# A change to a kernel

A Trainium2 kernel in Tile for eight cores. Each change is traced through the code before it is run; then its result is given, and at the end why.

## The inputs

From the reference program:

~~~python
D_MODEL = 1024
BATCH = 1
SEQ = 2048
DEPTH = 1
CHUNK = 64
N_BRANCH = 4
BRANCH = D_MODEL // N_BRANCH
D_MIX = N_BRANCH * BRANCH
EPS = 1e-6
CONV_A_WIDTH = 3
CONV_A_GROUPS = 4
GLA_HEADS = 4
GLA_DK = BRANCH // 2
GLA_DV = BRANCH
GLA_GATE_RANK = 16
GLA_TAU = 16.0
POOL_WINDOWS = (2, 4, 8, 16)
POOL_GROUP = BRANCH // len(POOL_WINDOWS)
SSD_HEAD_DIM = 64
SSD_HEADS = BRANCH // SSD_HEAD_DIM
SSD_GROUPS = 2
SSD_STATE = 128
SSD_CONV = 4
SSD_XBC = BRANCH + 2 * SSD_GROUPS * SSD_STATE
PROJ_SPLITS = (BRANCH, BRANCH, BRANCH, BRANCH,
               GLA_DK, GLA_DK, GLA_DV, GLA_GATE_RANK, GLA_DV,
               BRANCH, BRANCH,
               BRANCH, SSD_XBC, SSD_HEADS)
D_PROJ = sum(PROJ_SPLITS)
kernel_name = 'hybrid_parallel_conv_gla_pool_ssd'
_first_inputs = setup_float32
_narrow_inputs = setup_float32
~~~

The reference program's inputs, by name, type and shape, before any split over the cores:

~~~text
x: bfloat16 [1, 2048, 1024]
norm_w: bfloat16 [1, 1024]
w_in: bfloat16 [1, 1024, 3348]
conv_a_w: bfloat16 [1, 3, 256]
gla_gate_w: bfloat16 [1, 16, 128]
gla_gate_b: bfloat16 [1, 128]
gla_norm_w: bfloat16 [1, 64]
pool_w: bfloat16 [1, 4, 64, 64]
pool_scale: bfloat16 [1, 256]
ssd_conv_w: bfloat16 [1, 4, 768]
ssd_conv_b: bfloat16 [1, 768]
ssd_dt_bias: bfloat16 [1, 4]
ssd_a_log: bfloat16 [1, 4]
ssd_d: bfloat16 [1, 4]
ssd_norm_w: bfloat16 [1, 256]
w_out: bfloat16 [1, 1024, 1024]
final_norm_w: bfloat16 [1024]
~~~

## The kernel

This version passes the check below. Parts that the changes do not touch are left out, as marked.

~~~python
import ml_dtypes
import numpy as np
import concourse.bass as bass
import concourse.tile as tile
from concourse import mybir
from concourse.libnrt import CoreAddress, get_dma_mask_from_physical
from concourse.replica_groups import logical_to_physical_core_id
F32 = mybir.dt.float32
BF16 = mybir.dt.bfloat16
ACT = mybir.ActivationFunctionType
ALU = mybir.AluOpType
ENG = mybir.EngineType
EPS = 1e-6
T = 256
HALO = 16
TW = T + HALO
KT = 8
GROUPS = [list(range(8))]
WINS = (2, 4, 8, 16)
C_AH, C_AB, C_AC, C_AZ = 0, 256, 512, 768
C_Q, C_K, C_V, C_LR = 1024, 1152, 1280, 1536
C_GZ, C_PU, C_PZ, C_SZ = 1552, 1808, 2064, 2320
C_XBC, C_DT = 2576, 3344
V_NORM, V_SC, V_SB = 0, 8, 32
V_CA, V_PS, V_SN, V_GN = 0, 6, 8, 10
def input_shard_spec():
    return {}
# ... lines 28 to 30 left out
    same = (p[:, None] // 64) == (p[None, :] // 64)
# ... lines 32 to 54 left out
def kernel(tc: tile.TileContext, ins: dict, outs: list) -> None:
# ... lines 56 to 58 left out
    w_in = ins["w_in"][0].rearrange("(k p) c -> p k c", p=128)
    w_out = ins["w_out"][0].rearrange("(k p) c -> p k c", p=128)
# ... lines 61 to 64 left out
    with ExitStack() as st:
# ... lines 66 to 68 left out
        def sb(shape, name, dt=BF16):
            return wp.tile(shape, dt, name=name)
        def psum(shape, name):
            n = int(np.prod(shape[1:]))
            t = pp.tile([128, 512], F32, tag="bank", name=name)
            v = t[: shape[0], :n]
            if len(shape) == 3:
                v = v.rearrange("p (a b) -> p a b", a=shape[1])
            return v
# ... lines 78 to 87 left out
        per = sb([128, percore.shape[2]], "per", F32)
# ... lines 89 to 99 left out
        ident, uch, ufull = (cb[:, 128 * i:128 * (i + 1)] for i in range(3))
# ... lines 101 to 110 left out
        nc.gpsimd.dma_start(out=stB[V_GN:V_GN + 1, :].rearrange("o (r c) -> o r c", r=2),
                            in_=ins["gla_norm_w"][0:1, :].unsqueeze(1).broadcast_to([1, 2, 64]))
        def wload(dst, src, c0, c1, parts, eng=nc.sync):
            step = KT // parts
            for i in range(parts):
                s = slice(i * step, (i + 1) * step)
                eng.dma_start(out=dst[:, s, :], in_=src[:, s, c0:c1])
        wc = sb([128, KT, 256], "wc")
        wq = sb([128, KT, 532], "wq")
        wx = sb([128, 2, KT, 256], "wx")
        wz = sb([128, 2, KT, 512], "wz")
        wa = sb([128, KT, 1024], "wa")
        wo = sb([128, KT, 1024], "wo")
        nc.sync.dma_start(out=wq[:, :, 528:532], in_=w_in[:, :, C_DT:C_DT + 4])
        wload(wq[:, :, 0:528], w_in, C_Q, C_GZ, 2)
        wload(wx[:, 0], w_in, C_XBC, C_XBC + 256, 1)
        wload(wx[:, 1], w_in, C_XBC + 256, C_XBC + 512, 1)
        wload(wc, w_in, C_XBC + 512, C_DT, 1)
        for h in range(2):
            wload(wz[:, h], w_in, C_GZ + 512 * h, C_GZ + 512 * h + 512, 1)
        wload(wa, w_in, 0, 1024, 2)
        def warm_up(n, name):
            ps = psum([128, 512], name)
            for _ in range(n):
                nc.tensor.matmul(ps, lhsT=warm[:, 0:128], rhs=warm[:], start=True, stop=True)
        warm_up(8, "warm0")
        epst = sb([128, 1], "epst", F32)
# ... lines 138 to 144 left out
        lrT = sb([128, T], "lrT")
        nc.vector.memset(lrT[:], 0.0)
        nc.vector.memset(lrT[32:33, :], 1.0)
        nc.vector.memset(lrT[64:65, :], -1.0)
        Fp = sb([128, 16, 5], "Fp", F32)
        nc.vector.memset(Fp[:], 1.0)
        ext = sb([128, 168], "ex", F32)
        nc.vector.memset(ext[:], 0.0)
        ex = ext[:, 0:160].bitcast(BF16)
        junk = sb([128, 1024], "junk")
        fin = [sb([128, 1024], f"fin{a}") for a in range(2)]
        ss = sb([128, 3], "ss", F32)
        nc.scalar.activation(junk[:], xm[:, 0, :], ACT.Square, accum_out=ss[:, 0:1])
        pvp = pp.tile([128, 512], F32, tag="bank", name="pvp")[:, :].bitcast(BF16)
        nc.tensor.transpose(pvp[:, 0:38], stA[0:38, :], ident[:38, :38])
        warm_up(8, "warm1")
        nc.vector.scalar_tensor_tensor(fin[1][:], xm[:, 1, :], 1.0, xm[:, 1, :], ALU.mult, ALU.mult,
                                       accum_out=ss[:, 1:2])
        pv = sb([128, 38], "pv", F32)
        nc.vector.tensor_copy(pv[:], pvp[:, 0:38])
        nc.scalar.activation(junk[:], xh[:], ACT.Square, accum_out=ss[:, 2:3])
        rstd = sb([128, 3], "rstd", F32)
        nc.scalar.activation(rstd[:], ss[:], ACT.Ln, bias=epst[:], scale=1.0 / 1024)
        nc.scalar.activation(rstd[:], rstd[:], ACT.Exp, scale=-0.5)
        dg = sb([128, 3, 128], "dg")
        nc.vector.tensor_scalar(dg[:, 0, :], ident, rstd[:, 0:1], None, ALU.mult)
# ... lines 171 to 175 left out
        for k in range(KT):
            ps = psum([128, TW], f"xTp{k}")
            ks = slice(128 * k, 128 * k + 128)
            for a in range(2):
                o = HALO + 128 * a
                nc.tensor.matmul(ps[:, o:o + 128], lhsT=xm[:, a, ks], rhs=dg[:, a, :], start=True, stop=True)
            nc.tensor.matmul(ps[:, 0:HALO], lhsT=xh[:, ks], rhs=dg[:, 2, 0:HALO], start=True, stop=True)
            if k % 2 == 0:
                nc.vector.tensor_scalar(xT[:, k, :], ps, pv[:, k:k + 1], None, ALU.mult)
            else:
                nc.scalar.activation(xT[:, k, :], ps, ACT.Copy, scale=pv[:, k:k + 1])
        def proj(wt, c0, name, halo=0):
            ps = psum([128, T + halo], name)
            for k in range(KT):
                nc.tensor.matmul(ps, lhsT=wt[:, k, c0:c0 + 128], rhs=xT[:, k, HALO - halo:],
                                 start=(k == 0), stop=(k == KT - 1))
            return ps
        dsk = sb([128, 4], "dsk")
        nc.gpsimd.dma_start(out=dsk[:], in_=ins["ssd_d"][0:1, :].broadcast_to([128, 4]))
        pw = sb([128, 2, 128], "pw")
        nc.gpsimd.memset(pw[:], 0.0)
        for o in range(2):
            nc.gpsimd.dma_start(out=pw[64 * o:64 * o + 64, :, 64 * o:64 * o + 64],
                                in_=ins["pool_w"][0].rearrange("(i o) c d -> o c i d", o=2)[o])
        bd = sb([128, 4, 256], "bd")
        nc.gpsimd.memset(bd[:], 0.0)
        fnw = sb([128, 1024], "fnw")
        nc.gpsimd.dma_start(out=fnw[:], in_=ins["final_norm_w"][None, :].broadcast_to([128, 1024]))
        uT = sb([128, 6, T + 4], "uT")
        cvT = sb([128, 4, T], "cvT")
        acc = sb([128, 2, T], "acc", F32)
        CT = sb([128, 2, T], "CT")
        dgs = sb([128, 4, 2, 128], "dgs")
        for j in range(4):
            nc.gpsimd.tensor_tensor(dgs[:, j], ident.unsqueeze(1).broadcast_to([128, 2, 128]),
                                    pv[:, V_SC + 6 * j + 4:V_SC + 6 * j + 6].unsqueeze(2).broadcast_to([128, 2, 128]), ALU.mult)
        def tap(i, j):
            return pv[:, V_SC + 6 * j + i:V_SC + 6 * j + i + 1]
        def xbc(i):
            wt, c0 = (wx[:, i // 2], 128 * (i % 2)) if i < 4 else (wc, 128 * (i - 4))
            nc.scalar.copy(uT[:, i, :], proj(wt, c0, f"xbc{i}", halo=4))
        def conv(*steps):
            for i, j in steps:
                if j == 0:
                    nc.vector.tensor_scalar(acc[:, i % 2], uT[:, i, 1:1 + T], tap(i, 0), pv[:, V_SB + i:V_SB + i + 1], ALU.mult, ALU.add)
                else:
                    dst = cvT[:, i, :] if j == 3 else acc[:, i % 2]
                    nc.vector.scalar_tensor_tensor(dst, uT[:, i, 1 + j:1 + j + T], tap(i, j), acc[:, i % 2], ALU.mult, ALU.add)
        kv = sb([128, 2, 404], "kv")
        def kv_block(a):
            ps = psum([128, 404], f"kv{a}")
            o = HALO + 128 * a
            for k in range(KT):
                nc.tensor.matmul(ps, lhsT=xT[:, k, o:o + 128], rhs=wq[:, k, 128:532],
                                 start=(k == 0), stop=(k == KT - 1))
            nc.scalar.copy(kv[:, a, :], ps)
# ... lines 232 to 234 left out
        lrp = pp.tile([128, 512], F32, tag="bank", name="lrp")[:, :].bitcast(BF16)
# ... lines 236 to 246 left out
        L = psum([128, 2, 132], "L")
# ... lines 248 to 262 left out
        X = sb([128, 2, 8, 4], "X")
# ... lines 264 to 268 left out
        G = psum([128, 312], "G")
# ... lines 270 to 272 left out
        for a in range(2):
            nc.tensor.matmul(Gr[:, a, :], lhsT=uch, rhs=la[:, a, :], start=True, stop=True)
        nc.tensor.matmul(Ge[:, 0, :], lhsT=ufull, rhs=la[:, 0, 128:132], start=True, stop=False)
        nc.tensor.matmul(Ge[:, 0, :], lhsT=ones[:], rhs=la[:, 1, 128:132], start=False, stop=True)
        nc.tensor.matmul(Ge[:, 1, :], lhsT=ufull, rhs=la[:, 1, 128:132], start=True, stop=True)
        for a in range(2):
            nc.tensor.matmul(Gt[:, :, 4], lhsT=la[:, a, 0:128], rhs=ind[:, a, :], start=(a == 0), stop=(a == 1))
        for a in range(2):
            nc.tensor.matmul(Gt[:, :, 0:4], lhsT=ones[:], rhs=X[:, a], start=(a == 0), stop=(a == 1))
        eg = sb([128, 312], "eg", F32)
        nc.scalar.activation(eg[:], G, ACT.Exp, scale=1.0 / 16)
        er = eg[:, 0:264].rearrange("p (a c) -> p a c", a=2)
        ee = eg[:, 264:272].rearrange("p (a h) -> p a h", a=2)
        DP = eg[:, 272:312].rearrange("p (c g) -> p c g", c=8)
        D, P = DP[:, 0:4], DP[:, 4:8]
        nc.scalar.preload_act_table_set("silu_and_others")
        conv((2, 0), (3, 0), (2, 1), (3, 1))
        xbc(5)
        ws = sb([128, 2, 2, 4], "ws", F32)
        nc.vector.scalar_tensor_tensor(ws[:, 1], ee, -1.0, lsd[:], ALU.mult, ALU.mult)
        nc.vector.scalar_tensor_tensor(ws[:, 0], er[:, :, 128:132], -1.0, lsd[:], ALU.mult, ALU.mult)
        nc.vector.tensor_copy(ext[:, 160:165], P[:, 3, :])
        kdec = sb([128, 2, 128], "kdec")
        nc.vector.tensor_tensor(kdec[:], kv[:, :, 0:128], er[:, :, 0:128], ALU.mult)
        us = []
        def pool_u(i):
            u = sb([128, TW], f"u{i}")
            nc.scalar.copy(u[:], proj(wz[:, 0], C_PU - C_GZ + 128 * i, f"pu{i}", halo=HALO))
            us.append(u)
        conv((2, 2), (3, 2), (2, 3), (3, 3))
        qT = sb([128, T], "qT")
        nc.scalar.activation(qT[:], proj(wq, 0, "q"), ACT.Copy, scale=32 ** -0.5)
        xsB = sb([128, 2, 512], "xsB")
        xw = sb([128, 2, 2, 256], "xw")
        def weigh(i, a):
            nc.vector.tensor_tensor(xw[:, i, a].rearrange("p (h q) -> p h q", h=4),
                                    xsB[:, a, 0:256].rearrange("p (h q) -> p h q", h=4),
                                    ws[:, i, a].unsqueeze(2).broadcast_to([128, 4, 64]), ALU.mult)
        Lc = sb([128, 4, 5, 64], "Lc", F32)
        def chain(c):
            if c == 0:
                nc.vector.tensor_copy(Lc[:, 0, 4, :], gu[0][:, 0, :])
            else:
                nc.vector.scalar_tensor_tensor(Lc[:, c, 4, :], Lc[:, c - 1, 4, :], D[:, c, 4:5], gu[c % 2][:, c // 2, :],
                                               ALU.mult, ALU.add)
            if c == 3:
                nc.vector.tensor_copy(ex[:, 256:320], Lc[:, 3, 4, :])
        zg = sb([128, 2, T], "zg")
        zs = sb([128, 2, T], "zs")
        pzs = sb([128, 2, T], "pzs")
        def gate(dst, h, c0, i):
            nc.scalar.activation(dst[:, i, :], proj(wz[:, h], c0 - C_GZ - 512 * h + 128 * i, f"z{c0}_{i}"), ACT.Silu)
        pool_u(0)
        gu = [psum([128, 2, 64], f"gu{c}") for c in range(2)]
        for cc in range(2):
            r = slice(64 * cc, 64 * cc + 64)
            for b in range(2):
                for h in range(4):
                    nc.tensor.matmul(gu[cc][32 * h:32 * h + 32, b, :], lhsT=kdec[r, b, 32 * h:32 * h + 32],
                                     rhs=kv[r, b, 128 + 64 * h:192 + 64 * h], start=True, stop=True,
                                     tile_position=(64 * cc, 32 * h))
        pool_u(1)
        for a in range(2):
            ps = pp.tile([128, 512], F32, tag="bank", name=f"cv{a}")[:, :].bitcast(BF16)[:, 0:512]
            for i in range(4):
                nc.tensor.transpose(ps[:, 128 * i:128 * i + 128], cvT[:, i, 128 * a:128 * a + 128], ident)
            nc.scalar.activation(xsB[:, a, :], ps, ACT.Silu)
        chain(0)
        chain(1)
        weigh(1, 0)
        chain(2)
        weigh(1, 1)
        chain(3)
        gate(zg, 0, C_GZ, 0)
        gate(zg, 0, C_GZ, 1)
        Ep = psum([128, 256], "Ep")
        for g in range(2):
            for a in range(2):
                nc.tensor.matmul(Ep[:, 128 * g:128 * g + 128], lhsT=xsB[:, a, 256 + 128 * g:384 + 128 * g],
                                 rhs=xw[:, 1, a, 128 * g:128 * g + 128], start=(a == 0), stop=(a == 1))
        nc.vector.tensor_copy(ex[:, 0:256], Ep)
        exgt = sb([128, 8, 168], "exg", F32)
        exg = exgt[:].bitcast(BF16)
        with tc.collective(replica_groups=GROUPS, shared_outs=[exgt[:]], sems=1) as cc_:
            (recv,) = cc_.sems
            inc = cc_.remote_dma_broadcast_einops(exgt[:], ext[:], remote_sem=recv, repeat="R p f -> S p R f")
            cc_.wait_inc(recv, inc, acquire=[exgt[:]])
        mixT = sb([128, KT, T], "mixT")
        for a in range(2):
            weigh(0, a)
        for g in range(2):
            ps = psum([128, T], f"cc{g}")
            for j in range(4):
                nc.tensor.matmul(ps, lhsT=dgs[:, j, g, :], rhs=uT[:, 4 + g, 1 + j:1 + j + T],
                                 start=(j == 0), stop=(j == 3))
            nc.scalar.activation(CT[:, g, :], ps, ACT.Silu, bias=pv[:, V_SB + 4 + g:V_SB + 5 + g])
        wload(wo, w_out, 0, 1024, 2, nc.scalar)
        gate(zs, 1, C_SZ, 0)
        cur = sb([128, 2, TW], "cur")
        pwa = sb([128, 2, 128], "pwa")
        pwn = sb([128, 2, 128], "pwn")
        for i in range(2):
            for g in range(2):
                pr_ = slice(64 * g, 64 * g + 64)
                nc.vector.tensor_scalar(pwa[pr_, i, :], pw[pr_, i, :], 1.0 / WINS[2 * i + g], None, ALU.mult)
        nc.vector.tensor_scalar(pwn[:], pw[:], -1.0, None, ALU.mult)
        def windows(i):
            eng = nc.gpsimd
            u = us[i]
            s2 = sb([128, TW], f"s2{i}", F32)
            eng.tensor_tensor(s2[:, 1:], u[:, 1:], u[:, :-1], ALU.add)
            src, lo = s2, 1
            for n, sh in enumerate([] if i == 0 else [2, 4]):
                nxt = sb([128, TW], f"s{i}_{n}", F32)
                eng.tensor_tensor(nxt[:, lo + sh:], src[:, lo + sh:], src[:, lo:TW - sh], ALU.add)
                src, lo = nxt, lo + sh
            sh = (2, 8)[i]
            eng.tensor_copy(cur[0:64, i, HALO:], src[0:64, HALO:])
            eng.tensor_tensor(cur[64:, i, HALO:], src[64:, HALO:], src[64:, HALO - sh:TW - sh], ALU.add)
            eng.tensor_tensor(cur[:, i, HALO:2 * HALO], cur[:, i, HALO:2 * HALO], per[:, 1 + 16 * i:17 + 16 * i], ALU.mult)
        su = [psum([128, 2, 256], f"su{c}") for c in range(2)]
        for cc in range(2):
            r = slice(64 * cc, 64 * cc + 64)
            for a in range(2):
                for g in range(2):
                    nc.tensor.matmul(su[cc][:, a, 128 * g:128 * g + 128], lhsT=xsB[r, a, 256 + 128 * g:384 + 128 * g],
                                     rhs=xw[r, 0, a, 128 * g:128 * g + 128], start=True, stop=True,
                                     tile_position=(64 * cc, 0))
        tl = sb([128, 256], "tl", F32)
        t4 = tl[:].rearrange("p (h q) -> p h q", h=4)
        for c in range(4):
            sc = su[c % 2][:, c // 2, :].rearrange("p (h q) -> p h q", h=4)
            if c == 0:
                nc.vector.tensor_copy(Lc[:, 0, 0:4, :], sc)
            else:
                nc.vector.tensor_tensor(t4, Lc[:, c - 1, 0:4, :], D[:, c, 0:4].unsqueeze(2).broadcast_to([128, 4, 64]), ALU.mult)
                nc.vector.tensor_tensor(Lc[:, c, 0:4, :], t4, sc, ALU.add)
        S = sb([128, 320], "S", F32)
        def incoming():
            nc.vector.tensor_tensor(Fp[:, 0:8, :], exgt[:, :, 160:165],
                                    per[:, 41:49].unsqueeze(2).broadcast_to([128, 8, 5]), ALU.max)
            f1 = sb([128, 15, 5], "f1", F32)
            nc.vector.tensor_tensor(f1[:], Fp[:, 0:15, :], Fp[:, 1:16, :], ALU.mult)
            f2 = sb([128, 13, 5], "f2", F32)
            nc.vector.tensor_tensor(f2[:], f1[:, 0:13, :], f1[:, 2:15, :], ALU.mult)
            cf = sb([128, 8, 5], "cf", F32)
            nc.vector.tensor_tensor(cf[:], f2[:, 1:9, :], f2[:, 5:13, :], ALU.mult)
            nc.vector.tensor_tensor(cf[:], cf[:], per[:, 33:41].unsqueeze(2).broadcast_to([128, 8, 5]), ALU.mult)
            pr = sb([128, 7, 5, 64], "pr")
            for eng, r0, r1 in ((nc.gpsimd, 4, 7), (nc.vector, 0, 4)):
                eng.tensor_tensor(pr[:, r0:r1], exg[:, r0:r1, 0:320].rearrange("p r (g q) -> p r g q", g=5),
                                  cf[:, r0:r1, :].unsqueeze(3).broadcast_to([128, r1 - r0, 5, 64]), ALU.mult)
            prf = pr[:].rearrange("p r g q -> p r (g q)")
            s2 = sb([128, 2, 320], "t2s", F32)
            nc.vector.tensor_tensor(s2[:], prf[:, 0:2], prf[:, 2:4], ALU.add)
            s3 = sb([128, 320], "t3s", F32)
            nc.gpsimd.tensor_tensor(s3[:], prf[:, 4], prf[:, 5], ALU.add)
            nc.gpsimd.tensor_tensor(s3[:], s3[:], prf[:, 6], ALU.add)
            nc.vector.tensor_tensor(s2[:, 0], s2[:, 0], s2[:, 1], ALU.add)
            nc.vector.tensor_tensor(S[:], s2[:, 0], s3[:], ALU.add)
        Sb = sb([128, 4, 256], "Sb")
        tmp = sb([128, 4, 5, 64], "tmp", F32)
        def states(a):
            c = slice(2 * a, 2 * a + 2)
            nc.vector.tensor_tensor(tmp[:, c], S[:].rearrange("p (g q) -> p g q", g=5).unsqueeze(1).broadcast_to([128, 2, 5, 64]),
                                    P[:, c, :].unsqueeze(3).broadcast_to([128, 2, 5, 64]), ALU.mult)
            nc.vector.tensor_tensor(Sb[:, c, :].rearrange("p c (h q) -> p c h q", h=4), tmp[:, c, 0:4, :], Lc[:, c, 0:4, :], ALU.add)
            for h in range(4):
                hp = slice(32 * h, 32 * h + 32)
                nc.gpsimd.tensor_tensor(bd[hp, c, 64 * h:64 * h + 64], tmp[hp, c, 4, :], Lc[hp, c, 4, :], ALU.add)
        windows(0)
        xd = sb([128, 2, 256], "xd")
        for a in range(2):
            nc.gpsimd.tensor_tensor(xd[:, a].rearrange("p (h q) -> p h q", h=4),
                                    xsB[:, a, 0:256].rearrange("p (h q) -> p h q", h=4),
                                    dsk[:].unsqueeze(2).broadcast_to([128, 4, 64]), ALU.mult)
        incoming()
        gate(zs, 1, C_SZ, 1)
        nc.scalar.activation(zg[:], zg[:], ACT.Copy, scale=pw2[:, V_GN:V_GN + 1])
        gate(pzs, 1, C_PZ, 0)
        gate(pzs, 1, C_PZ, 1)
        windows(1)
        def pool_mix(i):
            pm = psum([128, T], f"pm{i}")
            nc.tensor.matmul(pm, lhsT=pwn[:, i, :], rhs=us[i][:, HALO:], start=True, stop=False)
            nc.tensor.matmul(pm, lhsT=pwa[:, i, :], rhs=cur[:, i, HALO:], start=False, stop=True)
            nc.vector.scalar_tensor_tensor(mixT[:, 4 + i, :], pm, pw2[:, V_PS + i:V_PS + i + 1], pzs[:, i, :], ALU.mult, ALU.mult)
        acs = sb([128, 2, T + 4], "acs")
        ua = sb([128, 2, T + 4], "ua")
        azs = sb([128, 2, T], "azs")
        ta = sb([128, 2, T], "ta")
        def gate_a(i):
            nc.scalar.activation(azs[:, i, :], proj(wa, C_AZ + 128 * i, f"az{i}"), ACT.Silu)
        bank_a = {}
        def front_a(i, a):
            h = 4 if a == 0 else 0
            t0 = 128 * a
            n = 128 + h
            bank = psum([128, 2 * n + 128], f"fa{i}{a}")
            bank_a[i, a] = (bank[:, 0:n], bank[:, n:2 * n], bank[:, 2 * n:2 * n + 128])
            for v, col, lead in zip(bank_a[i, a], (C_AC, C_AH, C_AB), (h, h, 0)):
                for k in range(KT):
                    nc.tensor.matmul(v, lhsT=wa[:, k, col + 128 * i:col + 128 * i + 128],
                                     rhs=xT[:, k, HALO + t0 - lead:HALO + t0 + 128], start=(k == 0), stop=(k == KT - 1))
            nc.scalar.copy(acs[:, i, t0 + 4 - h:t0 + 132], bank_a[i, a][0])
        def mid_a(i, a):
            h = 4 if a == 0 else 0
            t0 = 128 * a
            s_ = slice(t0 + 4 - h, t0 + 132)
            nc.vector.tensor_tensor(ua[:, i, s_], bank_a[i, a][1], acs[:, i, s_], ALU.mult)
            nc.vector.tensor_tensor(ta[:, i, t0:t0 + 128], bank_a[i, a][2], azs[:, i, t0:t0 + 128], ALU.mult)
        def back_a(i, a):
            t0 = 128 * a
            pcv = bank_a[i, a][0][:, 0:128]
            for j in range(3):
                nc.tensor.matmul(pcv, lhsT=dga[:, 2 * j + i, :], rhs=ua[:, i, t0 + 2 + j:t0 + 130 + j], start=(j == 0), stop=(j == 2))
            nc.vector.tensor_tensor(mixT[:, i, t0:t0 + 128], pcv, ta[:, i, t0:t0 + 128], ALU.mult)
        gate_a(0)
        gate_a(1)
        nc.scalar.preload_act_table_set("natural_log_exp_and_others")
        front_a(0, 0)
        front_a(1, 0)
        states(0)
        front_a(0, 1)
        mid_a(0, 0)
        mid_a(1, 0)
        sq = sb([128, 2, 4, 128], "sq")
        yz = sb([128, 2, 2, 128], "yz", F32)
        rs = sb([128, 2, 3, 128], "rs", F32)
        ot = sb([128, 2, 2, 128], "ot", F32)
        yo = [None, None]
        def scans(a):
            ps = psum([128, 4, 128], f"yo{a}")
            yo[a] = ps
            for g in range(2):
                gs = slice(128 * g, 128 * g + 128)
                nc.tensor.matmul(ps[:, g, :], lhsT=xd[:, a, gs], rhs=ident, start=True, stop=False)
                for c in range(2):
                    t0 = 128 * a + 64 * c
                    nc.tensor.matmul(ps[:, g, 64 * c:64 * c + 64], lhsT=Sb[:, 2 * a + c, gs], rhs=CT[:, g, t0:t0 + 64],
                                     start=False, stop=(c == 1))
            for i in range(2):
                for c in range(2):
                    t0 = 128 * a + 64 * c
                    nc.tensor.matmul(ps[:, 2 + i, 64 * c:64 * c + 64], lhsT=bd[:, 2 * a + c, 128 * i:128 * i + 128],
                                     rhs=qT[:, t0:t0 + 64], start=True, stop=True)
            tk = slice(128 * a, 128 * a + 128)
            nc.vector.tensor_tensor(yz[:, a], ps[:, 0:2, :], zs[:, :, tk], ALU.mult)
            nc.scalar.activation(sq[:, a, 2:4, :], ps[:, 2:4, :], ACT.Square)
            nc.scalar.activation(sq[:, a, 0:2, :], yz[:, a], ACT.Square)
        nps = [None, None]
        def norm_sums(a):
            ps = nps[a] = psum([128, 3, 128], f"nrm{a}")
            nc.tensor.matmul(ps[:, 1:3, :], lhsT=bd4[:], rhs=sq[:, a, 2:4, :], start=True, stop=True)
            for g in range(2):
                nc.tensor.matmul(ps[:, 0, :], lhsT=ones[:], rhs=sq[:, a, g, :], start=(g == 0), stop=(g == 1))
        def norm_rstd(a):
            nc.scalar.activation(rs[:, a], nps[a], ACT.Ln, bias=epst[:], scale=1.0 / 256)
            nc.scalar.activation(rs[:, a], rs[:, a], ACT.Exp, scale=-0.5)
        def norm_apply(a):
            tk = slice(128 * a, 128 * a + 128)
            for g in range(2):
                nc.vector.scalar_tensor_tensor(mixT[:, 6 + g, tk], yz[:, a, g, :], pw2[:, V_SN + g:V_SN + g + 1], rs[:, a, 0, :],
                                               ALU.mult, ALU.mult)
            nc.vector.tensor_tensor(ot[:, a], yo[a][:, 2:4, :], rs[:, a, 1:3, :], ALU.mult)
            nc.vector.tensor_tensor(mixT[:, 2:4, tk], ot[:, a], zg[:, :, tk], ALU.mult)
        po = [[None, None], [None, None]]
        def head(a, ks):
            for n in range(2):
                ps = psum([128, 512], f"out{a}{n}")
                po[a][n] = ps
                nsl = slice(512 * n, 512 * n + 512)
                nc.tensor.matmul(ps, lhsT=ident, rhs=xm[:, a, nsl], start=True, stop=False)
                for k in ks:
                    nc.tensor.matmul(ps, lhsT=mixT[:, k, 128 * a:128 * a + 128], rhs=wo[:, k, nsl], start=False, stop=False)
# ... lines 548 to 550 left out
        pf = sb([128, 1024], "pf", F32)
        def tail(a, *ks):
            for part in ks:
                for n in range(2):
                    nsl = slice(512 * n, 512 * n + 512)
                    for k in part:
                        nc.tensor.matmul(po[a][n], lhsT=mixT[:, k, 128 * a:128 * a + 128], rhs=wo[:, k, nsl],
                                         start=False, stop=(k == ks[-1][-1]))
                    if part is ks[-1]:
                        nc.scalar.activation(junk[:, nsl], po[a][n], ACT.Square, accum_out=fs[:, a, n:n + 1])
                        nc.vector.tensor_tensor(pf[:, nsl], po[a][n], fnw[:, nsl], ALU.mult)
                        if n == 0:
                            nc.vector.tensor_scalar(fb[:, a:a + 1], fs[:, a, 0:1], 1.0 / 1024, EPS, ALU.mult, ALU.add)
        def final(a):
            nc.scalar.activation(fr[:, a, 0:1], fs[:, a, 1:2], ACT.Ln, bias=fb[:, a:a + 1], scale=1.0 / 1024)
            nc.scalar.activation(fr[:, a, 1:2], fr[:, a, 0:1], ACT.Exp, scale=-0.5)
            nc.scalar.activation(fin[a][:, 0:512], pf[:, 0:512], ACT.Copy, scale=fr[:, a, 1:2])
            nc.vector.tensor_scalar(fin[a][:, 512:1024], pf[:, 512:1024], fr[:, a, 1:2], None, ALU.mult)
        scans(0)
        back_a(0, 0)
        back_a(1, 0)
        pool_mix(0)
        states(1)
        norm_sums(0)
        norm_rstd(0)
        front_a(1, 1)
        mid_a(0, 1)
        norm_apply(0)
        pool_mix(1)
        head(0, (0, 1, 4))
        scans(1)
        tail(0, (5, 6, 7), (2, 3))
        final(0)
        mid_a(1, 1)
        back_a(0, 1)
        norm_sums(1)
        norm_rstd(1)
        norm_apply(1)
        back_a(1, 1)
        head(1, (0, 4, 5))
        tail(1, (6, 7, 2, 3, 1))
        final(1)
        gat = [sb([128, 7, 1024], f"gat{a}") for a in range(2)]
        orow = out[0].rearrange("(r a p) d -> p a r d", a=2, p=128)
        with tc.collective(replica_groups=GROUPS, shared_outs=[g[:] for g in gat], sems=9) as cc_:
            for arm in tc.SwitchCoreId([ENG.Pool, ENG.SP], n=128):
                rank = arm.logical % 8
                phys = [logical_to_physical_core_id(arm.logical - rank + r, 0) for r in range(8)]
                mask = [get_dma_mask_from_physical(phys[r], phys[0]) if r else 0 for r in range(8)]
                near = [r for r in range(1, 8) if CoreAddress.from_physical(phys[r]).rid == CoreAddress.from_physical(phys[0]).rid
                        and mask[r] == 0xFFFF]
# ... lines 602 to 615 left out
                else:
                    cc_.wait_entry_barrier(synchronizes=[g[:] for g in gat])
                    for s_, (a, ranks, c0, c1) in enumerate(pieces):
                        for r in ranks:
                            assert ranks == list(range(ranks[0], ranks[0] + len(ranks)))
                        cc_.wait_inc(cc_.sems[s_], sum(bin(mask[r]).count("1") for r in ranks),
                                     acquire=[gat[a][:, ranks[0] - 1:ranks[-1], c0:c1]])
                    def own(a):
                        nc.sync.dma_start(out=orow[:, a, 0], in_=fin[a][:])
                    def others(s_):
                        a, ranks, c0, c1 = pieces[s_]
                        r = slice(ranks[0], ranks[-1] + 1)
                        nc.sync.dma_start(out=orow[:, a, r, c0:c1], in_=gat[a][:, r.start - 1:r.stop - 1, c0:c1])
# ... lines 629 to 635 left out
~~~

## The check

Each version is built for the chip and then run in the instruction-level simulator with its race detector on. The run must end, and the outputs must be finite and agree with the reference within bounds. A version can fail by a data race, a semaphore race, a deadlock, NaN or inf, wrong values, a read of memory that it has not written, or a refusal by the build. The simulator fills memory that was never written with NaN and refuses most reads of bytes that still belong to an earlier tile. Tile gives a tile its slot at its first write; tiles of one tag take their slots in the order in which the code first writes them, while other ready work may be reordered; a deadlock over slots is found when the kernel is built.

## Change 1, to the kernel above

~~~diff
--- before.py
+++ after.py
@@ -128,7 +128,6 @@
         wload(wc, w_in, C_XBC + 512, C_DT, 1)
         for h in range(2):
             wload(wz[:, h], w_in, C_GZ + 512 * h, C_GZ + 512 * h + 512, 1)
-        wload(wa, w_in, 0, 1024, 2)
         def warm_up(n, name):
             ps = psum([128, 512], name)
             for _ in range(n):
@@ -148,9 +147,15 @@
         nc.vector.memset(lrT[64:65, :], -1.0)
         Fp = sb([128, 16, 5], "Fp", F32)
         nc.vector.memset(Fp[:], 1.0)
-        ext = sb([128, 168], "ex", F32)
-        nc.vector.memset(ext[:], 0.0)
-        ex = ext[:, 0:160].bitcast(BF16)
+        ext = sb([128, 160], "ex", F32)
+        ex = ext[:].bitcast(BF16)
+        dect = sb([128, 8], "dec", F32)
+        nc.vector.memset(dect[:], 0.0)
+        decg = sb([128, 8, 8], "decg", F32)
+        exgt = sb([128, 8, 160], "exg", F32)
+        exg = exgt[:].bitcast(BF16)
+        exchange = ExitStack()
+        cx = exchange.enter_context(tc.collective(replica_groups=GROUPS, shared_outs=[decg[:], exgt[:]], sems=2))
         junk = sb([128, 1024], "junk")
         fin = [sb([128, 1024], f"fin{a}") for a in range(2)]
         ss = sb([128, 3], "ss", F32)
@@ -197,10 +202,7 @@
         for o in range(2):
             nc.gpsimd.dma_start(out=pw[64 * o:64 * o + 64, :, 64 * o:64 * o + 64],
                                 in_=ins["pool_w"][0].rearrange("(i o) c d -> o c i d", o=2)[o])
-        bd = sb([128, 4, 256], "bd")
-        nc.gpsimd.memset(bd[:], 0.0)
         fnw = sb([128, 1024], "fnw")
-        nc.gpsimd.dma_start(out=fnw[:], in_=ins["final_norm_w"][None, :].broadcast_to([128, 1024]))
         uT = sb([128, 6, T + 4], "uT")
         cvT = sb([128, 4, T], "cvT")
         acc = sb([128, 2, T], "acc", F32)
@@ -285,13 +287,17 @@
         ee = eg[:, 264:272].rearrange("p (a h) -> p a h", a=2)
         DP = eg[:, 272:312].rearrange("p (c g) -> p c g", c=8)
         D, P = DP[:, 0:4], DP[:, 4:8]
+        nc.vector.tensor_copy(dect[:, 0:5], P[:, 3, :])
+        inc = cx.remote_dma_broadcast_einops(decg[:], dect[:], remote_sem=cx.sems[0], repeat="R p f -> S p R f")
+        cx.wait_inc(cx.sems[0], inc, acquire=[decg[:]])
+        for c0 in (C_AZ, C_AC, C_AH):
+            nc.scalar.dma_start(out=wa[:, :, c0:c0 + 256], in_=w_in[:, :, c0:c0 + 256])
         nc.scalar.preload_act_table_set("silu_and_others")
         conv((2, 0), (3, 0), (2, 1), (3, 1))
         xbc(5)
         ws = sb([128, 2, 2, 4], "ws", F32)
         nc.vector.scalar_tensor_tensor(ws[:, 1], ee, -1.0, lsd[:], ALU.mult, ALU.mult)
         nc.vector.scalar_tensor_tensor(ws[:, 0], er[:, :, 128:132], -1.0, lsd[:], ALU.mult, ALU.mult)
-        nc.vector.tensor_copy(ext[:, 160:165], P[:, 3, :])
         kdec = sb([128, 2, 128], "kdec")
         nc.vector.tensor_tensor(kdec[:], kv[:, :, 0:128], er[:, :, 0:128], ALU.mult)
         us = []
@@ -299,6 +305,24 @@
             u = sb([128, TW], f"u{i}")
             nc.scalar.copy(u[:], proj(wz[:, 0], C_PU - C_GZ + 128 * i, f"pu{i}", halo=HALO))
             us.append(u)
+        cur = sb([128, 2, TW], "cur")
+        def windows(i):
+            eng = nc.gpsimd
+            u = us[i]
+            src = sb([128, TW], f"s2{i}", F32)
+            eng.tensor_tensor(src[:, 1:], u[:, 1:], u[:, :-1], ALU.add)
+            yield
+            lo = 1
+            for n, sh in enumerate([] if i == 0 else [2, 4]):
+                nxt = sb([128, TW], f"s{i}_{n}", F32)
+                eng.tensor_tensor(nxt[:, lo + sh:], src[:, lo + sh:], src[:, lo:TW - sh], ALU.add)
+                src, lo = nxt, lo + sh
+                yield
+            sh = (2, 8)[i]
+            eng.tensor_copy(cur[0:64, i, HALO:], src[0:64, HALO:])
+            eng.tensor_tensor(cur[64:, i, HALO:], src[64:, HALO:], src[64:, HALO - sh:TW - sh], ALU.add)
+            eng.tensor_tensor(cur[:, i, HALO:2 * HALO], cur[:, i, HALO:2 * HALO], per[:, 1 + 16 * i:17 + 16 * i], ALU.mult)
+            yield
         conv((2, 2), (3, 2), (2, 3), (3, 3))
         qT = sb([128, T], "qT")
         nc.scalar.activation(qT[:], proj(wq, 0, "q"), ACT.Copy, scale=32 ** -0.5)
@@ -337,6 +361,10 @@
             for i in range(4):
                 nc.tensor.transpose(ps[:, 128 * i:128 * i + 128], cvT[:, i, 128 * a:128 * a + 128], ident)
             nc.scalar.activation(xsB[:, a, :], ps, ACT.Silu)
+        for _ in windows(0):
+            pass
+        win1 = windows(1)
+        next(win1), next(win1)
         chain(0)
         chain(1)
         weigh(1, 0)
@@ -344,52 +372,29 @@
         weigh(1, 1)
         chain(3)
         gate(zg, 0, C_GZ, 0)
-        gate(zg, 0, C_GZ, 1)
         Ep = psum([128, 256], "Ep")
         for g in range(2):
             for a in range(2):
                 nc.tensor.matmul(Ep[:, 128 * g:128 * g + 128], lhsT=xsB[:, a, 256 + 128 * g:384 + 128 * g],
                                  rhs=xw[:, 1, a, 128 * g:128 * g + 128], start=(a == 0), stop=(a == 1))
         nc.vector.tensor_copy(ex[:, 0:256], Ep)
-        exgt = sb([128, 8, 168], "exg", F32)
-        exg = exgt[:].bitcast(BF16)
-        with tc.collective(replica_groups=GROUPS, shared_outs=[exgt[:]], sems=1) as cc_:
-            (recv,) = cc_.sems
-            inc = cc_.remote_dma_broadcast_einops(exgt[:], ext[:], remote_sem=recv, repeat="R p f -> S p R f")
-            cc_.wait_inc(recv, inc, acquire=[exgt[:]])
+        inc = cx.remote_dma_broadcast_einops(exgt[:], ext[:], remote_sem=cx.sems[1], repeat="R p f -> S p R f")
+        cx.wait_inc(cx.sems[1], inc, acquire=[exgt[:]])
+        exchange.close()
+        gate(zg, 0, C_GZ, 1)
+        nc.scalar.dma_start(out=wa[:, :, C_AB:C_AB + 256], in_=w_in[:, :, C_AB:C_AB + 256])
+        wload(wo, w_out, 0, 1024, 2, nc.scalar)
+        nc.scalar.dma_start(out=fnw[:], in_=ins["final_norm_w"][None, :].broadcast_to([128, 1024]))
+        for _ in win1:
+            pass
+        xd = sb([128, 2, 256], "xd")
+        for a in range(2):
+            nc.gpsimd.tensor_tensor(xd[:, a].rearrange("p (h q) -> p h q", h=4),
+                                    xsB[:, a, 0:256].rearrange("p (h q) -> p h q", h=4),
+                                    dsk[:].unsqueeze(2).broadcast_to([128, 4, 64]), ALU.mult)
+        for a in range(2):
+            weigh(0, a)
         mixT = sb([128, KT, T], "mixT")
-        for a in range(2):
-            weigh(0, a)
-        for g in range(2):
-            ps = psum([128, T], f"cc{g}")
-            for j in range(4):
-                nc.tensor.matmul(ps, lhsT=dgs[:, j, g, :], rhs=uT[:, 4 + g, 1 + j:1 + j + T],
-                                 start=(j == 0), stop=(j == 3))
-            nc.scalar.activation(CT[:, g, :], ps, ACT.Silu, bias=pv[:, V_SB + 4 + g:V_SB + 5 + g])
-        wload(wo, w_out, 0, 1024, 2, nc.scalar)
-        gate(zs, 1, C_SZ, 0)
-        cur = sb([128, 2, TW], "cur")
-        pwa = sb([128, 2, 128], "pwa")
-        pwn = sb([128, 2, 128], "pwn")
-        for i in range(2):
-            for g in range(2):
-                pr_ = slice(64 * g, 64 * g + 64)
-                nc.vector.tensor_scalar(pwa[pr_, i, :], pw[pr_, i, :], 1.0 / WINS[2 * i + g], None, ALU.mult)
-        nc.vector.tensor_scalar(pwn[:], pw[:], -1.0, None, ALU.mult)
-        def windows(i):
-            eng = nc.gpsimd
-            u = us[i]
-            s2 = sb([128, TW], f"s2{i}", F32)
-            eng.tensor_tensor(s2[:, 1:], u[:, 1:], u[:, :-1], ALU.add)
-            src, lo = s2, 1
-            for n, sh in enumerate([] if i == 0 else [2, 4]):
-                nxt = sb([128, TW], f"s{i}_{n}", F32)
-                eng.tensor_tensor(nxt[:, lo + sh:], src[:, lo + sh:], src[:, lo:TW - sh], ALU.add)
-                src, lo = nxt, lo + sh
-            sh = (2, 8)[i]
-            eng.tensor_copy(cur[0:64, i, HALO:], src[0:64, HALO:])
-            eng.tensor_tensor(cur[64:, i, HALO:], src[64:, HALO:], src[64:, HALO - sh:TW - sh], ALU.add)
-            eng.tensor_tensor(cur[:, i, HALO:2 * HALO], cur[:, i, HALO:2 * HALO], per[:, 1 + 16 * i:17 + 16 * i], ALU.mult)
         su = [psum([128, 2, 256], f"su{c}") for c in range(2)]
         for cc in range(2):
             r = slice(64 * cc, 64 * cc + 64)
@@ -407,51 +412,48 @@
             else:
                 nc.vector.tensor_tensor(t4, Lc[:, c - 1, 0:4, :], D[:, c, 0:4].unsqueeze(2).broadcast_to([128, 4, 64]), ALU.mult)
                 nc.vector.tensor_tensor(Lc[:, c, 0:4, :], t4, sc, ALU.add)
-        S = sb([128, 320], "S", F32)
-        def incoming():
-            nc.vector.tensor_tensor(Fp[:, 0:8, :], exgt[:, :, 160:165],
-                                    per[:, 41:49].unsqueeze(2).broadcast_to([128, 8, 5]), ALU.max)
-            f1 = sb([128, 15, 5], "f1", F32)
-            nc.vector.tensor_tensor(f1[:], Fp[:, 0:15, :], Fp[:, 1:16, :], ALU.mult)
-            f2 = sb([128, 13, 5], "f2", F32)
-            nc.vector.tensor_tensor(f2[:], f1[:, 0:13, :], f1[:, 2:15, :], ALU.mult)
-            cf = sb([128, 8, 5], "cf", F32)
-            nc.vector.tensor_tensor(cf[:], f2[:, 1:9, :], f2[:, 5:13, :], ALU.mult)
-            nc.vector.tensor_tensor(cf[:], cf[:], per[:, 33:41].unsqueeze(2).broadcast_to([128, 8, 5]), ALU.mult)
-            pr = sb([128, 7, 5, 64], "pr")
-            for eng, r0, r1 in ((nc.gpsimd, 4, 7), (nc.vector, 0, 4)):
-                eng.tensor_tensor(pr[:, r0:r1], exg[:, r0:r1, 0:320].rearrange("p r (g q) -> p r g q", g=5),
-                                  cf[:, r0:r1, :].unsqueeze(3).broadcast_to([128, r1 - r0, 5, 64]), ALU.mult)
-            prf = pr[:].rearrange("p r g q -> p r (g q)")
-            s2 = sb([128, 2, 320], "t2s", F32)
-            nc.vector.tensor_tensor(s2[:], prf[:, 0:2], prf[:, 2:4], ALU.add)
-            s3 = sb([128, 320], "t3s", F32)
-            nc.gpsimd.tensor_tensor(s3[:], prf[:, 4], prf[:, 5], ALU.add)
-            nc.gpsimd.tensor_tensor(s3[:], s3[:], prf[:, 6], ALU.add)
-            nc.vector.tensor_tensor(s2[:, 0], s2[:, 0], s2[:, 1], ALU.add)
-            nc.vector.tensor_tensor(S[:], s2[:, 0], s3[:], ALU.add)
-        Sb = sb([128, 4, 256], "Sb")
+        for g in range(2):
+            ps = psum([128, T], f"cc{g}")
+            for j in range(4):
+                nc.tensor.matmul(ps, lhsT=dgs[:, j, g, :], rhs=uT[:, 4 + g, 1 + j:1 + j + T],
+                                 start=(j == 0), stop=(j == 3))
+            nc.scalar.activation(CT[:, g, :], ps, ACT.Silu, bias=pv[:, V_SB + 4 + g:V_SB + 5 + g])
+        gate(zs, 1, C_SZ, 0)
+        pwa = sb([128, 2, 128], "pwa")
+        pwn = sb([128, 2, 128], "pwn")
+        for i in range(2):
+            for g in range(2):
+                pr_ = slice(64 * g, 64 * g + 64)
+                nc.vector.tensor_scalar(pwa[pr_, i, :], pw[pr_, i, :], 1.0 / WINS[2 * i + g], None, ALU.mult)
+        nc.vector.tensor_scalar(pwn[:], pw[:], -1.0, None, ALU.mult)
+        nc.vector.tensor_tensor(Fp[:, 0:8, :], decg[:, :, 0:5], per[:, 41:49].unsqueeze(2).broadcast_to([128, 8, 5]), ALU.max)
+        f1 = sb([128, 15, 5], "f1", F32)
+        nc.vector.tensor_tensor(f1[:], Fp[:, 0:15, :], Fp[:, 1:16, :], ALU.mult)
+        f2 = sb([128, 13, 5], "f2", F32)
+        nc.vector.tensor_tensor(f2[:], f1[:, 0:13, :], f1[:, 2:15, :], ALU.mult)
+        cf = sb([128, 8, 5], "cf", F32)
+        nc.vector.tensor_tensor(cf[:], f2[:, 1:9, :], f2[:, 5:13, :], ALU.mult)
+        nc.vector.tensor_tensor(cf[:], cf[:], per[:, 33:41].unsqueeze(2).broadcast_to([128, 8, 5]), ALU.mult)
+        pr = sb([128, 7, 5, 64], "pr")
+        def decayed(eng, r0, r1):
+            eng.tensor_tensor(pr[:, r0:r1], exg[:, r0:r1, 0:320].rearrange("p r (g q) -> p r g q", g=5),
+                              cf[:, r0:r1, :].unsqueeze(3).broadcast_to([128, r1 - r0, 5, 64]), ALU.mult)
+        Sb = sb([128, 4, 5, 64], "Sb")
         tmp = sb([128, 4, 5, 64], "tmp", F32)
         def states(a):
             c = slice(2 * a, 2 * a + 2)
-            nc.vector.tensor_tensor(tmp[:, c], S[:].rearrange("p (g q) -> p g q", g=5).unsqueeze(1).broadcast_to([128, 2, 5, 64]),
+            nc.vector.tensor_tensor(tmp[:, c], S.rearrange("p (g q) -> p g q", g=5).unsqueeze(1).broadcast_to([128, 2, 5, 64]),
                                     P[:, c, :].unsqueeze(3).broadcast_to([128, 2, 5, 64]), ALU.mult)
-            nc.vector.tensor_tensor(Sb[:, c, :].rearrange("p c (h q) -> p c h q", h=4), tmp[:, c, 0:4, :], Lc[:, c, 0:4, :], ALU.add)
-            for h in range(4):
-                hp = slice(32 * h, 32 * h + 32)
-                nc.gpsimd.tensor_tensor(bd[hp, c, 64 * h:64 * h + 64], tmp[hp, c, 4, :], Lc[hp, c, 4, :], ALU.add)
-        windows(0)
-        xd = sb([128, 2, 256], "xd")
-        for a in range(2):
-            nc.gpsimd.tensor_tensor(xd[:, a].rearrange("p (h q) -> p h q", h=4),
-                                    xsB[:, a, 0:256].rearrange("p (h q) -> p h q", h=4),
-                                    dsk[:].unsqueeze(2).broadcast_to([128, 4, 64]), ALU.mult)
-        incoming()
+            nc.vector.tensor_tensor(Sb[:, c], tmp[:, c], Lc[:, c], ALU.add)
         gate(zs, 1, C_SZ, 1)
         nc.scalar.activation(zg[:], zg[:], ACT.Copy, scale=pw2[:, V_GN:V_GN + 1])
         gate(pzs, 1, C_PZ, 0)
+        decayed(nc.vector, 0, 2)
+        decayed(nc.gpsimd, 4, 6)
+        for g in range(5):
+            nc.scalar.activation(pr[:, 6, g, :], exg[:, 6, 64 * g:64 * g + 64], ACT.Copy, scale=cf[:, 6, g:g + 1])
+        decayed(nc.vector, 2, 4)
         gate(pzs, 1, C_PZ, 1)
-        windows(1)
         def pool_mix(i):
             pm = psum([128, T], f"pm{i}")
             nc.tensor.matmul(pm, lhsT=pwn[:, i, :], rhs=us[i][:, HALO:], start=True, stop=False)
@@ -488,14 +490,13 @@
                 nc.tensor.matmul(pcv, lhsT=dga[:, 2 * j + i, :], rhs=ua[:, i, t0 + 2 + j:t0 + 130 + j], start=(j == 0), stop=(j == 2))
             nc.vector.tensor_tensor(mixT[:, i, t0:t0 + 128], pcv, ta[:, i, t0:t0 + 128], ALU.mult)
         gate_a(0)
+        S = psum([128, 320], "S")
+        for r in (0, 1, 4, 2, 3, 5, 6):
+            nc.tensor.matmul(S, lhsT=ident, rhs=pr[:, r].rearrange("p g q -> p (g q)"), start=(r == 0), stop=(r == 6))
         gate_a(1)
+        states(0)
+        states(1)
         nc.scalar.preload_act_table_set("natural_log_exp_and_others")
-        front_a(0, 0)
-        front_a(1, 0)
-        states(0)
-        front_a(0, 1)
-        mid_a(0, 0)
-        mid_a(1, 0)
         sq = sb([128, 2, 4, 128], "sq")
         yz = sb([128, 2, 2, 128], "yz", F32)
         rs = sb([128, 2, 3, 128], "rs", F32)
@@ -509,13 +510,14 @@
                 nc.tensor.matmul(ps[:, g, :], lhsT=xd[:, a, gs], rhs=ident, start=True, stop=False)
                 for c in range(2):
                     t0 = 128 * a + 64 * c
-                    nc.tensor.matmul(ps[:, g, 64 * c:64 * c + 64], lhsT=Sb[:, 2 * a + c, gs], rhs=CT[:, g, t0:t0 + 64],
+                    nc.tensor.matmul(ps[:, g, 64 * c:64 * c + 64], lhsT=Sb[:, 2 * a + c, 2 * g:2 * g + 2, :].rearrange("p h q -> p (h q)"), rhs=CT[:, g, t0:t0 + 64],
                                      start=False, stop=(c == 1))
-            for i in range(2):
-                for c in range(2):
-                    t0 = 128 * a + 64 * c
-                    nc.tensor.matmul(ps[:, 2 + i, 64 * c:64 * c + 64], lhsT=bd[:, 2 * a + c, 128 * i:128 * i + 128],
-                                     rhs=qT[:, t0:t0 + 64], start=True, stop=True)
+            for c in range(2):
+                t0 = 128 * a + 64 * c
+                for h in range(4):
+                    r, o = slice(32 * h, 32 * h + 32), 64 * (h % 2)
+                    nc.tensor.matmul(ps[o:o + 64, 2 + h // 2, 64 * c:64 * c + 64], lhsT=Sb[r, 2 * a + c, 4, :],
+                                     rhs=qT[r, t0:t0 + 64], start=True, stop=True, tile_position=(32 * h, o))
             tk = slice(128 * a, 128 * a + 128)
             nc.vector.tensor_tensor(yz[:, a], ps[:, 0:2, :], zs[:, :, tk], ALU.mult)
             nc.scalar.activation(sq[:, a, 2:4, :], ps[:, 2:4, :], ACT.Square)
@@ -566,29 +568,33 @@
             nc.scalar.activation(fr[:, a, 1:2], fr[:, a, 0:1], ACT.Exp, scale=-0.5)
             nc.scalar.activation(fin[a][:, 0:512], pf[:, 0:512], ACT.Copy, scale=fr[:, a, 1:2])
             nc.vector.tensor_scalar(fin[a][:, 512:1024], pf[:, 512:1024], fr[:, a, 1:2], None, ALU.mult)
+        front_a(0, 0)
         scans(0)
-        back_a(0, 0)
-        back_a(1, 0)
-        pool_mix(0)
-        states(1)
+        mid_a(0, 0)
+        front_a(1, 0)
         norm_sums(0)
         norm_rstd(0)
-        front_a(1, 1)
-        mid_a(0, 1)
+        mid_a(1, 0)
+        back_a(0, 0)
+        scans(1)
+        pool_mix(0)
         norm_apply(0)
+        back_a(1, 0)
+        front_a(0, 1)
         pool_mix(1)
-        head(0, (0, 1, 4))
-        scans(1)
-        tail(0, (5, 6, 7), (2, 3))
-        final(0)
-        mid_a(1, 1)
-        back_a(0, 1)
+        head(0, (0, 4, 6))
         norm_sums(1)
         norm_rstd(1)
+        tail(0, (7, 2, 3), (1, 5))
+        mid_a(0, 1)
+        final(0)
+        front_a(1, 1)
         norm_apply(1)
+        back_a(0, 1)
+        mid_a(1, 1)
+        head(1, (4, 5, 6))
         back_a(1, 1)
-        head(1, (0, 4, 5))
-        tail(1, (6, 7, 2, 3, 1))
+        tail(1, (7, 2, 3, 0, 1))
         final(1)
         gat = [sb([128, 7, 1024], f"gat{a}") for a in range(2)]
         orow = out[0].rearrange("(r a p) d -> p a r d", a=2, p=128)
~~~

### Trace

**1. The hunks in order.**
- `wload(wa, …)` leaves the sync queue.
- `ext` shrinks to [128,160]. New `dect` [128,8] and `decg` [128,8,8]; `exgt` moves up and shrinks to [128,8,160]. One collective `cx` with `sems=2` is held open by an `ExitStack`.
- `bd` and its memset go, and the `fnw` load moves.
- Decays are broadcast on `cx.sems[0]`. Three `wa` column blocks load from the scalar queue.
- `windows` becomes a generator and runs earlier. The state broadcast uses `cx.sems[1]`. The fourth `wa` block, `wo` and `fnw` load after it.
- `incoming` is replaced by a coefficient chain and `decayed`, with row 6 on ScalarE.
- `Sb` becomes [128,4,5,64]. `S` becomes a PSUM tile of tag "bank", summed by seven matmuls.
- In `scans`, the GLA product becomes four 32-row matmuls per chunk with `tile_position=(32 * h, o)`.
- The final schedule of fronts, scans, norms, heads and tails is permuted.

**2. Is every byte sent by the exchange written?** `ext` holds 320 bf16. `ex[:, 0:256]` comes from `Ep`, and `ex[:, 256:320]` from `chain(3)`, which precedes the broadcast. So the missing memset costs nothing. `dect` is zeroed over 8 columns, then 0:5 comes from `P[:, 3, :]`. Readers use `decg[:, :, 0:5]` and `exg[:, r0:r1, 0:320]`. All bytes are covered.

**3. Can the two waits be met by each other's increments?** The first uses `cx.sems[0]` with its own `inc` and acquires `decg`. The second uses `cx.sems[1]` and acquires `exgt`. `inc` is rebound only after its first use. Every core sends decays before it waits for them, and nothing needed for that send depends on a peer's states. The printed lines show no cycle. How the builder treats ordinary instructions inside an open collective is not visible and is not guessed.

**4. Is `wa` whole before use?** The starts are 768, 512, 0 and then 256, each 256 wide, together 0..1023. `gate_a` and `front_a` come later. `fnw` is loaded before `tail`. Closed.

**5. The generator.** `windows(0)` has an empty loop, so it makes `s20`, then writes `cur`. `win1` is advanced twice: first `s21`, then n=0 with sh=2, lo=1, writing from column 3. The later drain does n=1: sh=4, lo=3, writing from 7 and reading 3..267. The last step reads from HALO−8=8. Column 0 of `s2` is never read. `us[1]` exists after `pool_u(1)`. Pool touches only SBUF here.

**6. Are all of `pr`'s rows written?** Vector writes 0..1 and 2..3, gpsimd writes 4..5, and ScalarE writes row 6 for g=0..4, each with a [128,1] scale from `cf`. The matmul order 0,1,4,2,3,5,6 starts at r=0 and stops at r=6. The width is 320 fp32 = 1280 bytes, inside one bank. In `states`, only `S` is in PSUM while `P` is in `eg` (SBUF), so the one-PSUM-input rule holds.

**7. Is the new head layout right?** Formerly head h sat at `bd[hp, c, 64h:64h+64]`, giving output partition 64h mod 128 in block h//2. Now `lhsT=Sb[r, 2a+c, 4, :]` is [32,64] and `rhs=qT[r, …]` is [32,64]. The output is `ps[o:o + 64, 2 + h // 2, …]` with o = 0, 64, 0, 64. That is the same map, so the arithmetic agrees. The SSD part takes two groups of 64 columns from `Sb`, giving 128, as before.

**8. Can these matmuls run together in one bank?** `yo0` is [128,4,128] fp32 = 2048 bytes, exactly one bank. For a=0, c=0:
- h=0: rows 0–31, output partitions 0–63, columns 256–319.
- h=1: rows 32–63, partitions 64–127, columns 256–319.
- h=2: rows 64–95, partitions 0–63, columns 384–447.
- h=3: rows 96–127, partitions 64–127, columns 384–447.

Then c=1 repeats with columns 320–383 and 448–511. `yo1` does the same for a=1.

h=0 and h=2 use different row tiles and write the same bank in quadrants 0 and 1. h=1 and h=3 do so in quadrants 2 and 3. The columns are disjoint, but that does not help: the Trainium skill's PSUM page says that different row tiles may not access one bank at the same time, that software must synchronise them, and that two such writes to one bank × quadrant raise a collision at four or more columns. Here there are 64.

**9. Does anything order them?** All eight are on TensorE. The skill's TensorE page describes matmuls on distinct row groups starting about 4 ns apart and running concurrently, with in-order start and end. A 64-column matmul streams for over 26 ns even warm, so h=0 is still writing when h=2 begins. Between h=0 and h=2 stands only h=1, itself on another row tile. No wait lies between them, since all operands (`Sb`, `qT`) are ready together. Tile gives two TensorE instructions queue order only, which does not cover row tiles.

The contrast is in the same kernel: `gu` and `su` also use row tiles, 64*cc, but each `cc` has its own PSUM tile. Within `gu[cc]`, h changes only the column tile. The removed `bd` product used all 128 rows, so it had no row tiles. The removal takes that protection away and nothing takes its place.

**10. Accumulation bits.** Each head matmul has `start=True, stop=True`, and clearing bits in the bank harms no open group, since both y groups have ended. This part holds.

**11. PSUM slots in the new order.** az0, S, az1, fa00, yo0, fa10, nrm0, yo1, pm0, fa01, pm1, out00, out01, nrm1, fa11, out10. The pool's count is on a line left out. At `nrm1` the live tiles are yo1, fa01, out00, out01 and nrm1. `fa11` makes at most six with those. By then `back_a(0,0)`, `norm_apply(0)` and `back_a(1,0)` have freed theirs. No cycle is visible.

**12. Heads and tails.** a=0: 0,4,6 then 7,2,3 then 1,5, all eight, stopping at 5. a=1: 4,5,6 then 7,2,3,0,1, stopping at 1. Each `mixT` slice's writer precedes: `back_a(1,0)` and `pool_mix(1)` before `tail(0, …)`, `norm_apply(1)` before `tail(1, …)`. Each `mid_a` precedes its `back_a`. Space shrinks: `bd`, `t2s`, `t3s` and SBUF `S` go, outweighing `decg` and the larger `Sb`.

**13. Weighing.** The exchange, coverage, layout and schedule hold on the printed lines. The one fault is in `scans(0)`: four row tiles write one bank with nothing between them, on every schedule. The forecast is a PSUM bank conflict between the h=0 and h=2 writes (or already between h=0 and h=1, if the whole bank is counted), reported as a race. The remaining doubt is whether the simulator treats these row tiles as concurrent.

Verdict before the run: it fails with a data race (chance of passing: 15 in 100).

### Result

The version failed with a data race.

~~~text
concourse.bass_interp.WorkerRaceCondition: Worker process crashed during simulation: 1 (exit code 1), 2 (exit code 1), 4 (exit code 1), 5 (exit code 1), 6 (exit code 1), 7 (exit code 1), 8 (exit code 1)
Worker 1 raised bass_rust.PsumBankConflict: PSUM bank conflict (core 0): PE WRITE(yo0_709) and the earlier PE WRITE(yo0_709) both use PSUM bank 0, partitions 0-31, and nothing orders them: the earlier instruction is PE instruction #578 and engine PE is only synchronized with PE instructions through #500. PSUM collision: two Tensor Engine matmuls from different row tiles (stationary operands at SBUF partitions 0 and 64, tiling mode 32x64) write the same PSUM bank quadrant (partitions 0-63 and 0-63) without ordering. The PE array runs different row tiles of one tiling mode concurrently; on trn2  [cut]
Prior Instruction I-716 :  PE Matmult out=[dt.float32@yo0_709_set+256:[[512, 64], [1, 64]]] in=[dt.bfloat16@qT_413_set:[[256, 32], [1, 64]], dt.bfloat16@Sb_597_set+256:[[1280, 32], [1, 64]]] start_tensor_calc=True stop_tensor_calc=True tile_size=(32, 64) tile_position=(0, 0) ldweights=False  layer=timed_kernel
Current Instruction I-718 :  PE Matmult out=[dt.float32@yo0_709_set+384:[[512, 64], [1, 64]]] in=[dt.bfloat16@qT_413_set+16384:[[256, 32], [1, 64]], dt.bfloat16@Sb_597_set+82176:[[1280, 32], [1, 64]]] start_tensor_calc=True stop_tensor_calc=True tile_size=(32, 64) tile_position=(64, 0) ldweights=False  layer=timed_kernel
Prior Instruction Traceback:
File "kernel.py", line 572, in kernel
scans(0)
File "kernel.py", line 519, in scans
nc.tensor.matmul(ps[o:o + 64, 2 + h // 2, 64 * c:64 * c + 64], lhsT=Sb[r, 2 * a + c, 4, :],
~~~

## Trying a fix

Steps 8 and 9 found it: I-716 is h=0, c=0 (`yo0` +256, row 0), I-718 is h=2 (+384, row 64). PE #578 is only synchronized through #500. The message is cut after "on trn2". Using all 128 rows, with the head masking moved into `qT`, removes row tiles without bringing `bd` back.

~~~diff
--- before.py
+++ after.py
@@ -325,6 +325,10 @@
             yield
         conv((2, 2), (3, 2), (2, 3), (3, 3))
-        qT = sb([128, T], "qT")
-        nc.scalar.activation(qT[:], proj(wq, 0, "q"), ACT.Copy, scale=32 ** -0.5)
+        qT = sb([128, 2, 2, T], "qT")
+        nc.gpsimd.memset(qT[:], 0.0)
+        qps = proj(wq, 0, "q")
+        for h in range(4):
+            hp = slice(32 * h, 32 * h + 32)
+            nc.scalar.activation(qT[hp, h % 2, h // 2, :], qps[hp, :], ACT.Copy, scale=32 ** -0.5)
         xsB = sb([128, 2, 512], "xsB")
         xw = sb([128, 2, 2, 256], "xw")
@@ -515,8 +519,8 @@
             for c in range(2):
                 t0 = 128 * a + 64 * c
-                for h in range(4):
-                    r, o = slice(32 * h, 32 * h + 32), 64 * (h % 2)
-                    nc.tensor.matmul(ps[o:o + 64, 2 + h // 2, 64 * c:64 * c + 64], lhsT=Sb[r, 2 * a + c, 4, :],
-                                     rhs=qT[r, t0:t0 + 64], start=True, stop=True, tile_position=(32 * h, o))
+                for e in range(2):
+                    o = 64 * e
+                    nc.tensor.matmul(ps[o:o + 64, 2:4, 64 * c:64 * c + 64], lhsT=Sb[:, 2 * a + c, 4, :],
+                                     rhs=qT[:, e, :, t0:t0 + 64], start=True, stop=True, tile_position=(0, o))
             tk = slice(128 * a, 128 * a + 128)
             nc.vector.tensor_tensor(yz[:, a], ps[:, 0:2, :], zs[:, :, tk], ALU.mult)
~~~

Both products use row position 0 and write disjoint quadrants through column tiles, so no row-tile pair is left. Masked rows multiply finite states by zero, which keeps the head map. `qT` grows by 1536 bytes per partition, less than the removed `bd` alone held. The risks are the 128x64 tile with a three-dimensional output, and a later fault in the permuted tail that the first one hid. Chance of passing: 82 in 100.

The patched version passed the check.

The pass confirms that reading all 128 rows with masked `qT` cures the fault and hid no second one; the patched version was not run on a chip. The two hunks were tested together. It gives up the overlap of 32-row tiles and adds a memset and three copies, while `Sb` stays and `bd` stays out. One reading is off: "the earlier instruction is PE instruction #578", so "through #500" describes engine PE, not #578.

## Why change 1 failed

The deciding rule stands in the message and in the Trainium skill's PSUM page: row tiles of one tiling mode run concurrently, and software must order their writes to one bank quadrant. Before the change, the `bd` product's full height protected these lines.

The fault is real on a chip: that page reports error 1004 for such writes at four or more fp32 columns. This kernel was not run on one.

The trace in hindsight. The forecast was right. Steps 8 and 9 decided it, and they hold: the message names the h=0 and h=2 pair. Step 11's list stops one tile short, since `head(1, (4, 5, 6))` also writes `out11` after `out10`. Step 13's alternative, a conflict "already between h=0 and h=1", is not the reported pair: h=1 writes partitions 64-127. Its doubt whether the simulator treats row tiles as concurrent is settled: it does. Step 13 is also wrong that the one fault is in `scans(0)`: `scans(1)` issues the same products into `yo1`, as step 8 says, and has the same fault. Step 11 rested on a left-out pool count, and step 3 left open how the builder treats instructions inside an open collective. The patched version keeps both the tile order and the held-open collective, so neither blocked it.

To carry over. When a full-height matmul is split into pieces with different row positions in `tile_position`, list each piece's PSUM bank and 32-partition quadrants: two row tiles of one tiling mode must not write one bank quadrant without a wait or an explicit drain between them (the run reported only a shared bank quadrant, while the page's sentence given in step 8 speaks of the whole bank), because TensorE queue order and disjoint columns are not enough.
